# A change to a kernel

A Trainium2 kernel in Tile. Each change is traced through the code before it is run; then its result is given, and at the end why.

## The inputs

From the reference program:

~~~python
D_MODEL = 1024
BATCH = 1
SEQ = 128
DEPTH = 2
DEC_BATCH = 1
DEC_SEQ = 256
PAST_LEN = 128
GRID_W = 64
N_MIXERS = 2
N_S5_LAYERS = (DEPTH + 1) // 2
N_LRU_LAYERS = DEPTH // 2
S5_GROUP = 16
S5_GROUPS = D_MODEL // S5_GROUP
S5_STATE = 64
LRU_WIDTH = D_MODEL
LRU_BLOCKS = 16
LRU_BLOCK = LRU_WIDTH // LRU_BLOCKS
LRU_C = 8.0
CONV_W = 4
CONV_LEFT = 2
D_FF = 2816
ALPHA = (2.0 * DEPTH) ** 0.25
BETA = (8.0 * DEPTH) ** -0.25
LN_EPS = 1e-5
F32 = jnp.float32
kernel_name = "hybrid_s5_rglru_macaron_diffusion_step"
~~~

The reference program's inputs, by name, type and shape:

~~~text
x_prompt: float32 [1, 128, 1024]
x_sample: float32 [1, 256, 1024]
c: float32 [1, 1024]
state_s5: float32 [1, 1, 2, 2, 64, 64]
state_lru: float32 [1, 1, 2, 1024]
c_ctx: float32 [1024]
ada_w: float32 [2, 1024, 9216]
ada_b: float32 [2, 9216]
ln_g: float32 [2, 3, 1024]
ln_b: float32 [2, 3, 1024]
ffn_w_up: float32 [2, 2, 1024, 5632]
ffn_w_down: float32 [2, 2, 2816, 1024]
s5_w_in: float32 [1, 1024, 1024]
s5_a_re: float32 [1, 2, 64, 64]
s5_a_im: float32 [1, 2, 64, 64]
s5_log_dt: float32 [1, 2, 64]
s5_b_re: float32 [1, 64, 64, 16]
s5_b_im: float32 [1, 64, 64, 16]
s5_c_re: float32 [1, 64, 16, 64]
s5_c_im: float32 [1, 64, 16, 64]
s5_d: float32 [1, 1024]
s5_w_glu: float32 [1, 1024, 2048]
lru_w_in: float32 [1, 1024, 2048]
lru_conv_w: float32 [1, 4, 1024]
lru_conv_b: float32 [1, 1024]
lru_w_a: float32 [1, 2, 16, 64, 64]
lru_b_a: float32 [1, 2, 1024]
lru_w_x: float32 [1, 2, 16, 64, 64]
lru_b_x: float32 [1, 2, 1024]
lru_lambda: float32 [1, 2, 1024]
lru_w_out: float32 [1, 1024, 1024]
~~~

## The kernel

This version passes the check below. Parts that the changes do not touch are left out, as marked.

~~~python
from contextlib import ExitStack
import numpy as np
import concourse.bass as bass
from concourse import mybir
F32 = mybir.dt.float32
F32R = mybir.dt.float32r
I32 = mybir.dt.int32
ET = mybir.EngineType
AF = mybir.ActivationFunctionType
OP = mybir.AluOpType
PSUM = bass.MemoryType.PSUM
DRAM = bass.MemoryType.DRAM
D = 1024
NP, NS = 128, 256
N = NP + NS
KT = 8
FT = 22
ALPHA = 4.0 ** 0.25
EPS = 1e-5
Q = 8
NC_ = 49
ADA_BUFS = 3
NX = N + 4
CP = 64
LAG = 18
COLS = ((0, NP, 0), (NP, N, 1))
def vw(t, off, dims, p0=0, np_=None):
    ps, n = t.ap[0]
    n = n if np_ is None else np_
    return bass.AP(t.tensor, t.offset + p0 * ps + off, [[ps, n]] + [list(d) for d in dims])
def backbone(ctx, tc, a, o):
    nc = tc.nc
    V, S, G, PE = nc.vector, nc.scalar, nc.gpsimd, nc.tensor
    def pool(name, bufs=1, **k):
        return ctx.enter_context(tc.tile_pool(name=name, bufs=bufs, **k))
    def phase(st, name, side="left"):
        return st.enter_context(tc.tile_pool(name=name, bufs=1, side=side, reuse_waits="tile"))
    const = pool("const")
    rawp = pool("raw", 7)
    hip = pool("hi", 5)
    lop = pool("lo", 5)
    adp = pool("ada")
    evp = pool("ev", 2)
    act = pool("act")
    scr = pool("scr", 2)
    sml = pool("sml", 2)
    dram = pool("dram", space=DRAM)
    mmp = pool("mm", 6, space=PSUM)
    aux = pool("aux", 2, space=PSUM)
    def psum():
        return mmp.tile([128, 512], F32, name="mm", tag="mm")
    def psaux():
        return aux.tile([128, 512], F32, name="aux", tag="aux")
    def wtile():
        return scr.tile([128, N], F32, name="w", tag="w", bufs=4)
    cond = const.tile([128, KT, 38], F32, name="cond")
    nc.sync.dma_start(cond, a["cond"])
    mod = {}
    for l in range(2):
        for s in range(3):
            mod[l, s] = const.tile([128, 3, KT, 2], F32, name=f"mod{l}{s}")
    def ada_chunks():
        for l in range(2):
            for s in range(3):
                shift_scale = [[(0, tp), (1, tp)] for tp in range(4)] if (l, s) == (0, 0) else \
                    [[(kind, tp) for tp in range(4)] for kind in (0, 1)]
                for group in shift_scale + [[(2, tp) for tp in range(4)]]:
                    for j in range(len(group)):
                        for kh in range(2):
                            yield l, s, group, j, kh
    ada_todo = list(ada_chunks())
    ada_loaded = []
    ada_done = set()
    ada_acc = [None, None, 0]
    ada_pend = []
    ada_extra = [None, 0, 0]
    def ada_room(pool, bufs):
        assert not any(x[2] for x in ada_loaded)
        ada_extra[:] = pool, bufs, 0
    def ada_load(cap=99, q=nc.gpsimd):
        while ada_todo and len(ada_loaded) < min(cap, ADA_BUFS + ada_extra[1]):
            extra = ada_extra[2] < ada_extra[1]
            pool = ada_extra[0] if extra else adp
            w = pool.tile([128, 4, 256], F32, name="adaw", tag="adaw", bufs=ada_extra[1] if extra else ADA_BUFS)
            ada_extra[2] += extra
            c = ada_todo.pop(0)
            l, s, group, j, kh = c
            kind, tp = group[j]
            q.dma_start(w, a["ada_w"][l, s, kind * 4 + tp, kh])
            ada_loaded.append((c, w, extra))
    def ada_fill(n=1, load=True):
        for _ in range(n):
            if not ada_loaded:
                return
            (l, s, group, j, kh), w, extra = ada_loaded.pop(0)
            ada_extra[2] -= extra
            if kh == 0:
                ada_flush()
                ada_acc[0] = psaux()
            acc = ada_acc[0]
            for q in range(4):
                PE.matmul(acc[32 * q:32 * q + 32, :256], cond[:, kh * 4 + q, 6 - 2 * j:38 - 2 * j], w[:, q, :],
                          start=kh == 0, stop=kh == 1, tile_position=(0, 32 * q))
            if load:
                ada_load()
            if kh == 1:
                if j == 0:
                    ada_acc[1] = evp.tile([128, 256], F32, name="adae", tag="adae")
                    S.activation(ada_acc[1], acc[:, :256], AF.Copy)
                else:
                    V.tensor_tensor(ada_acc[1], ada_acc[1], acc[:, :256], op=OP.add)
                if j == len(group) - 1:
                    ada_pend.append((l, s, group, ada_acc[1]))
    def ada_flush():
        while ada_pend:
            l, s, group, ev = ada_pend.pop(0)
            ps = psaux()
            n = len(group)
            for c in range(2):
                PE.matmul(ps[:, 8 * c:8 * c + 8], ev[:, 128 * c:128 * c + 128], sel, start=True, stop=True)
            t = lambda k, tp: k * 8 + tp * 2
            t0, dt = t(*group[0]), t(*group[1]) - t(*group[0])
            V.tensor_tensor(vw(mod[l, s], 2 * t0, [[2, 2], [2 * dt, n], [1, 2]]), vw(ps, 0, [[8, 2], [2, n], [1, 2]]),
                            vw(ada_b, (l * 3 + s) * 24 + t0, [[1, 2], [dt, n], [0, 2]]), op=OP.add)
            ada_done.update((l, s, *x) for x in group)
    def ada_need(l, s, kinds=(0, 1, 2), tps=range(4)):
        while True:
            need = [x for x in ((l, s, k, t) for k in kinds for t in tps) if x not in ada_done]
            if not need:
                return
            if any((l, s, *x) in need for p in ada_pend for x in p[2] if p[:2] == (l, s)) or not ada_loaded:
                ada_flush()
            else:
                ada_fill(load=ada_extra[0] is None)
                if ada_extra[0] is not None:
                    ada_load(len(ada_loaded) + len(ada_todo) - 128, q=nc.sync)
    def load_const(name):
        t = const.tile(list(a[name].shape), F32, name="c_" + name)
        nc.sync.dma_start(t, a[name])
        return t
    fst = ExitStack()
    ada_room(phase(fst, "ada0"), 6)
    ada_load(4, nc.sync)
    sel = load_const("sel")
    ada_b = load_const("ada_b")
    S.activation(cond, cond, AF.Silu)
    r = act.tile([128, KT, N], F32, name="r")
    def load_x(*ks):
        for k in ks:
            nc.sync.dma_start(r[:, k, :], a["x"][k])
    load_x(0, 1)
    posr = load_const("posr")
    ones = const.tile([128, 128], F32, name="ones")
    G.memset(ones, 1.0)
    zero = const.tile([1, 32], F32R, name="zero")
    G.memset(zero.bitcast(F32), 0.0)
    omean = const.tile([128, 1], F32, name="omean")
    G.memset(omean, 1.0 / D)
    hh = act.tile([128, KT, 392], F32R, name="hh")
    hl = act.tile([128, KT, 392], F32R, name="hl")
    lag = const.tile([128, 6, KT], F32, name="lag")
    lab = const.tile([128, 6, KT], F32, name="lab")
    def fetched(src, n):
        raw = rawp.tile([128, 1024], F32, name="raw", tag="raw")
        nc.sync.dma_start(raw[:, :n], src)
        return raw
    def split_raw(raw, n, E=S):
        hi = hip.tile([128, 1024], F32R, name="hi", tag="hi")
        lo = lop.tile([128, 1024], F32R, name="lo", tag="lo")
        if E is S:
            S.activation(hi[:, :n], raw[:, :n], AF.Copy)
        else:
            E.tensor_copy(hi[:, :n], raw[:, :n])
        V.tensor_tensor(lo[:, :n], raw[:, :n], hi[:, :n], op=OP.subtract)
        return hi, lo
    def stream(src, n):
        return split_raw(fetched(src, n), n)
    def mm3(ps, w, c, xh, xl, start, stop):
        hi, lo = w
        PE.matmul(ps, hi[:, c:c + 128], xh, start=start, stop=False)
        PE.matmul(ps, hi[:, c:c + 128], xl, start=False, stop=False)
        PE.matmul(ps, lo[:, c:c + 128], xh, start=False, stop=stop)
    def load_pairs(srcs):
        return [[stream(src[:, kh * 1024:kh * 1024 + 1024], 1024) for src in srcs] for kh in range(2)]
    def pairs(w, n, xh, xl, at={}):
        ps = [(psum(), psum()) for _ in w[0]]
        for k in range(KT):
            if k in at:
                at[k]()
            for i, t in enumerate(w[k // 4]):
                for ag in range(2):
                    mm3(ps[i][ag][:, :n], t, k % 4 * 256 + ag * 128, xh[:, k, :n], xl[:, k, :n], k == 0, k == KT - 1)
        return ps
    def load_singles(srcs):
        return [stream(src, 1024) for src in srcs]
    def singles(w, n, xh, xl, at={}):
        ps = [psum() for _ in w]
        for k in range(KT):
            if k in at:
                at[k]()
            for i, t in enumerate(w):
                mm3(ps[i][:, :n], t, k * 128, xh[:, k, :n], xl[:, k, :n], k == 0, k == KT - 1)
        return ps
    def params(i, t0=0, t1=KT, out=None):
        m = mod[divmod(i, 3)]
        if out is None:
            out = (sml.tile([128, KT, 2], F32, name="gs", tag="gs"), sml.tile([128, KT, 2], F32, name="bs", tag="bs"))
# ... lines 208 to 217 left out
    def split_act(src, k, n):
        S.activation(hh[:, k, :n], src, AF.Copy)
        V.tensor_tensor(hl[:, k, :n], src, hh[:, k, :n], op=OP.subtract)
    def modulate(k, gs, bs):
        h = wtile()
        for c0, c1, g in COLS:
            S.activation(h[:, c0:c1], r[:, k, c0:c1], AF.Identity, bias=bs[:, k, g:g + 1], scale=gs[:, k, g:g + 1])
        split_act(h, k, N)
    class Norm:
        def __init__(self, i):
            self.i = i
            self.sums = (scr.tile([128, N], F32, name="sum1", tag="sum1", bufs=1),
                         scr.tile([128, N], F32, name="sum2", tag="sum2", bufs=1))
            self.st = ExitStack()
            if i < 5:
                ada_need(*divmod(i + 1, 3), kinds=(0, 1))
                self.gs, self.bs = params(i + 1)
                pp = phase(self.st, f"pre{i}", side="right")
                self.ph = pp.tile([128, KT, NX], F32R, name="ph")
                self.pl = pp.tile([128, KT, NX], F32R, name="pl")
                for j, t in enumerate((self.gs, self.bs)):
                    hi, lo = (x[:, :, N + 2 * j:N + 2 * j + 2] for x in (self.ph, self.pl))
                    S.activation(hi, t, AF.Copy)
                    V.tensor_tensor(lo, t, hi, op=OP.subtract)
        def add(self, m):
            s1, s2 = self.sums
# ... lines 244 to 251 left out
            if self.i < 5:
# ... lines 253 to 256 left out
                V.tensor_tensor(self.pl[:, m, :N], w, self.ph[:, m, :N], op=OP.subtract)
        def pre(self, load, group, srcs, n, then):
            w = [load(srcs[j:j + n]) for j in range(0, len(srcs), n)]
            ps = group(w[0], NX, self.ph, self.pl, {4: self.stats})
            for j, x in enumerate(w[1:]):
                ps = ps + group(x, NX, self.ph, self.pl, {} if j else {2: self.spread})
            nxt = load(then)
            self.rest()
            return ps, nxt
        def stats(self):
            st = psaux()
            for j in range(2):
                for c in range(3):
                    PE.matmul(st[:, j * 3 + c:j * 3 + c + 1], self.sums[j][:, 128 * c:128 * c + 128], omean,
                              start=True, stop=True)
            t = lambda n, w=3: sml.tile([128, w], F32, name=n, tag=n)
            mv, t3, y3, nv, nm = t("mv", 6), t("t3"), t("y3"), t("nv"), t("nm")
# ... lines 274 to 286 left out
        def spread(self):
            y3, nm = self.y3, self.nm
            self.rs = scr.tile([128, N], F32, name="rs", tag="rs", bufs=1)
            self.ms = scr.tile([128, N], F32, name="ms", tag="ms", bufs=1)
            for j, (v, dst) in enumerate(((y3, self.rs), (nm, self.ms))):
                dg = wtile()
                for c in range(3):
                    V.tensor_scalar(dg[:, c * 128:c * 128 + 128], ident, v[:, c:c + 1], None, op0=OP.mult)
                ps = psaux()
                PE.matmul(ps[:, :N], ones, dg, start=True, stop=True)
                S.activation(dst, ps[:, :N], AF.Copy)
        def rest(self):
            i = self.i
            for k in range(KT):
                V.tensor_tensor(r[:, k, :], r[:, k, :], self.rs, op=OP.mult)
                V.tensor_tensor(r[:, k, :], r[:, k, :], self.ms, op=OP.add)
                modulate(k, self.gs, self.bs)
                G.tensor_scalar(r[:, k, :], r[:, k, :], lag[:, i, k:k + 1], lab[:, i, k:k + 1],
                                op0=OP.mult, op1=OP.add)
        def final(self):
            i = self.i
            for k in range(KT):
                E = G if k in (2, 5) else V
                E.tensor_tensor(r[:, k, :], r[:, k, :], self.rs, op=OP.mult)
                E.tensor_tensor(r[:, k, :], r[:, k, :], self.ms, op=OP.add)
                y = wtile()
                S.activation(y, r[:, k, :], AF.Identity, bias=ln_b[:, i, k:k + 1], scale=ln_g[:, i, k:k + 1])
                nc.sync.dma_start(o["y"][k], y)
        def apply(self, ps):
            gw = sml.tile([128, 4], F32, name="gw", tag="gw", bufs=4)
            V.tensor_copy(gw, ps[:, N:NX])
            t = wtile()
            V.tensor_tensor(t, ps[:, :N], self.rs, op=OP.mult)
            for c0, c1, g in COLS:
                V.scalar_tensor_tensor(t[:, c0:c1], self.ms[:, c0:c1], gw[:, g:g + 1], t[:, c0:c1],
                                       op0=OP.mult, op1=OP.add)
            return t, (gw[:, 2:3], gw[:, 3:4])
        def close(self):
            self.st.close()
    def ffn(i, splits, prev, side, before_last=None, first=None):
# ... lines 327 to 329 left out
        gate = sml.tile([128, KT, 2], F32, name="gate", tag="gate")
        nf0 = sum(splits[:1])
        zs = []
        def finish(z):
            zh = zp.tile([128, N], F32R, name="zh", tag="zh", bufs=max(splits))
            zl = zp.tile([128, N], F32R, name="zl", tag="zl", bufs=max(splits))
            S.activation(zh, z, AF.Copy)
            V.tensor_tensor(zl, z, zh, op=OP.subtract)
            zs.append((zh, zl))
        def evac(pa, pg):
            sl = scr.tile([128, N], F32, name="sl", tag="sl")
            z = wtile()
            S.activation(sl, pg[:, :N], AF.Silu)
            V.tensor_tensor(z, sl, pa[:, :N], op=OP.mult)
            finish(z)
        def evac_pre(pa, pg):
            sl = scr.tile([128, N], F32, name="sl", tag="sl")
            tg, bg = prev.apply(pg)
            ta, ba = prev.apply(pa)
            for c0, c1, g in COLS:
                S.activation(sl[:, c0:c1], tg[:, c0:c1], AF.Silu, bias=bg[g])
            for c0, c1, g in COLS:
                V.scalar_tensor_tensor(ta[:, c0:c1], ta[:, c0:c1], ba[g], sl[:, c0:c1], op0=OP.add, op1=OP.mult)
            finish(ta)
        with ExitStack() as st:
            f0 = 0
            up = lambda f: a["up"][l, s, f]
            for si, nf in enumerate(splits):
                zs.clear()
                f = f0
                if si == 0:
                    if prev is None:
                        f = 3
                        pss = first(lambda kh: [stream(up(j)[:, kh * 1024:kh * 1024 + 1024], 1024) for j in range(f)])
# ... lines 364 to 366 left out
                    else:
                        zp = phase(st, f"z{i}")
                        f = 2
                        pss, w = prev.pre(load_pairs, pairs, [up(j) for j in range(f)], 1, [up(f)])
                        for ps in pss:
                            evac_pre(*ps)
# ... lines 373 to 381 left out
                if si == last:
                    if before_last is not None:
                        before_last()
                    norm = Norm(i)
                for m in range(KT):
                    ps = psum()
                    ws = [stream(a["down"][l, s, m, :, (f0 + k0) * 128:(f0 + min(k0 + 8, nf)) * 128],
                                 (min(k0 + 8, nf) - k0) * 128) for k0 in range(0, nf, 8)]
# ... lines 390 to 400 left out
    etd = dram.tile([16, 128, 1024], F32, name="etd")
    gd = dram.tile([16, 128, 1024], F32, name="gd")
    kd = dram.tile([2048, 240], F32, name="kd")
    td = dram.tile([128, 64, 128], F32, name="td")
    ud = dram.tile([KT, Q, 16, 8, NC_], F32, name="ud")
    yd = dram.tile([KT, Q, 16, 8, NC_], F32, name="yd")
    a8 = const.tile([128, 2, 2, 64], F32, name="a8")
    PI2 = (1.5703125, 4.837512969970703125e-4, 7.54978995489188e-8)
    MAGIC = 12582912.0
    def vexp(out, x, k, p):
        V.tensor_scalar(x, x, -87.0, 88.0, op0=OP.max, op1=OP.min)
        V.tensor_scalar(k, x, 1.4426950408889634, MAGIC, op0=OP.mult, op1=OP.add)
        V.tensor_scalar(k, k, MAGIC, None, op0=OP.subtract)
# ... lines 414 to 419 left out
        V.tensor_tensor(p, p, x, op=OP.mult)
        V.tensor_tensor(p, p, x, op=OP.mult)
        V.tensor_tensor(p, p, x, op=OP.add)
        V.tensor_scalar(p, p, 1.0, None, op0=OP.add)
        V.tensor_scalar(k, k, MAGIC + 127.0, None, op0=OP.add)
        V.tensor_scalar(k.bitcast(I32), k.bitcast(I32), 23, None, op0=OP.logical_shift_left)
        V.tensor_tensor(out, p, k, op=OP.mult)
    def s5_tables(gp_):
        par = gp_.tile([128, 192], F32, name="s5par")
        nc.sync.dma_start(par, a["s5a"])
        dsk = gp_.tile([128, 16], F32, name="s5dsk")
        nc.sync.dma_start(dsk, a["s5d"])
        mask = gp_.tile([128, 16], F32, name="s5mask")
        nc.sync.dma_start(mask, a["s5mask"])
        are, aim, ldt = par[:, 0:64], par[:, 64:128], par[:, 128:192]
        dt, mag, ang, kq, rr, z, sn, cs, t0, t1 = [gp_.tile([128, 64], F32, name=f"s5t{j}") for j in range(10)]
        vexp(dt, ldt, t0, t1)
        V.tensor_tensor(z, dt, are, op=OP.mult)
        vexp(mag, z, t0, t1)
        V.tensor_tensor(ang, dt, aim, op=OP.mult)
        yield
        V.tensor_scalar(t0, ang, 2.0 / np.pi, MAGIC, op0=OP.mult, op1=OP.add)
        V.tensor_scalar(kq, t0, MAGIC, None, op0=OP.subtract)
# ... lines 443 to 445 left out
        V.tensor_tensor(z, rr, rr, op=OP.mult)
        V.tensor_scalar(t0, z, -1.9515295891e-4, 8.3321608736e-3, op0=OP.mult, op1=OP.add)
        V.tensor_tensor(t0, t0, z, op=OP.mult)
        V.scalar_tensor_tensor(t0, t0, -1.6666654611e-1, z, op0=OP.add, op1=OP.mult)
        V.tensor_tensor(t0, t0, rr, op=OP.mult)
        V.tensor_tensor(sn, t0, rr, op=OP.add)
        V.tensor_scalar(t0, z, 2.443315711809948e-5, -1.388731625493765e-3, op0=OP.mult, op1=OP.add)
        V.tensor_tensor(t0, t0, z, op=OP.mult)
        V.scalar_tensor_tensor(t0, t0, 4.166664568298827e-2, z, op0=OP.add, op1=OP.mult)
        V.tensor_tensor(t0, t0, z, op=OP.mult)
        V.scalar_tensor_tensor(t0, z, -0.5, t0, op0=OP.mult, op1=OP.add)
        V.tensor_scalar(cs, t0, 1.0, None, op0=OP.add)
        V.tensor_scalar(t0, kq, 0.25, -0.375, op0=OP.mult, op1=OP.add)
        V.tensor_scalar(t0, t0, MAGIC, None, op0=OP.add)
        V.tensor_scalar(t0, t0, MAGIC, None, op0=OP.subtract)
        V.scalar_tensor_tensor(kq, t0, -4.0, kq, op0=OP.mult, op1=OP.add)
        V.tensor_scalar(t0, kq, 2.0, None, op0=OP.is_equal)
        V.tensor_scalar(t1, kq, 0.0, None, op0=OP.is_equal)
        V.tensor_tensor(t1, t1, t0, op=OP.subtract)
        V.tensor_scalar(t0, kq, 3.0, None, op0=OP.is_equal)
        V.tensor_scalar(ang, kq, 1.0, None, op0=OP.is_equal)
        V.tensor_tensor(ang, ang, t0, op=OP.subtract)
        V.tensor_tensor(rr, sn, t1, op=OP.mult)
        V.tensor_tensor(z, cs, ang, op=OP.mult)
        V.tensor_tensor(rr, rr, z, op=OP.add)
        V.tensor_tensor(z, cs, t1, op=OP.mult)
        V.tensor_tensor(t0, sn, ang, op=OP.mult)
        V.tensor_tensor(z, z, t0, op=OP.subtract)
        pw = gp_.tile([128, 2, 9, 64], F32, name="s5pw", tag="gch", bufs=2)
# ... lines 475 to 479 left out
        tp = gp_.tile([128, 2, 640], F32, name="s5tp")
        tq = gp_.tile([128, 640], F32, name="s5tq")
        def cmul(outr, outi, ar, ai, br, bi, dims):
            p = [vw(tp, j * 640, dims) for j in range(2)]
            V.tensor_tensor(p[0], ar, br, op=OP.mult)
            V.tensor_tensor(p[1], ai, bi, op=OP.mult)
            V.tensor_tensor(outr, p[0], p[1], op=OP.subtract)
            V.tensor_tensor(p[0], ar, bi, op=OP.mult)
            V.tensor_tensor(p[1], ai, br, op=OP.mult)
            V.tensor_tensor(outi, p[0], p[1], op=OP.add)
        for h in (1, 2, 4):
            P = lambda ri, e: vw(pw, ri * 576 + e * 64, [[64, h], [1, 64]])
            B = lambda ri: vw(pw, ri * 576 + h * 64, [[0, h], [1, 64]])
            cmul(P(0, h + 1), P(1, h + 1), P(0, 1), P(1, 1), B(0), B(1), [[64, h], [1, 64]])
        V.tensor_tensor(t0, are, are, op=OP.mult)
        V.tensor_tensor(t1, aim, aim, op=OP.mult)
        V.tensor_tensor(t0, t0, t1, op=OP.add)
# ... lines 497 to 499 left out
        V.tensor_tensor(t0, mag, are, op=OP.mult)
        V.tensor_tensor(t1, ang, aim, op=OP.mult)
        V.tensor_tensor(t0, t0, t1, op=OP.add)
        V.tensor_tensor(sn, t0, dt, op=OP.mult)
        V.tensor_tensor(t0, ang, are, op=OP.mult)
        V.tensor_tensor(t1, mag, aim, op=OP.mult)
        V.tensor_tensor(t0, t0, t1, op=OP.subtract)
        V.tensor_tensor(cs, t0, dt, op=OP.mult)
# ... lines 508 to 511 left out
        pe = gp_.tile([128, 2, 8, 64], F32, name="s5pe")
        pg = gp_.tile([128, 2, 10, 64], F32, name="s5pg")
# ... lines 514 to 521 left out
        def build_e(ch):
            g0 = ch * 4
            bc = gp_.tile([128, 4, 64], F32, name="s5bc", tag="bc", bufs=2)
            nc.sync.dma_start(bc, a["s5bc"][ch])
            ncr = gp_.tile([128, 64], F32, name="s5ncr", tag="ncr")
            V.tensor_scalar(ncr, bc[:, 2, :], -1.0, None, op0=OP.mult)
            bb = gp_.tile([128, 2, 80], F32, name="s5bb", tag="bb", bufs=2)
# ... lines 529 to 533 left out
            E = gp_.tile([128, 4, 2, 128], F32, name="s5E", tag="ech")
# ... lines 535 to 539 left out
        def build_g(ch, bc, ncr):
            g0 = ch * 4
            Gt = gp_.tile([128, 4, 2, 160], F32, name="s5G", tag="gch", bufs=2)
# ... lines 543 to 555 left out
        def store_e(ch, E):
            eo = gp_.tile([128, 1024], F32, name="s5eo", tag="eo")
            for j in range(2):
                pt = psum()
                for b in range(4):
                    PE.transpose(pt[:, b * 128:b * 128 + 128], E[:, j * 2 + b // 2, b % 2, :], ident)
                S.activation(eo[:, j * 512:j * 512 + 512], pt, AF.Copy)
                yield
            nc.gpsimd.dma_start(etd[ch], eo)
        def taps(ch, bb, Gt):
            kx = (psum(), psum())
            for ri in range(2):
                for d in range(2):
# ... lines 569 to 572 left out
            ks = gp_.tile([128, 240], F32, name="s5ks", tag="ks")
# ... lines 574 to 593 left out
            nc.gpsimd.dma_start(td[16 * s:16 * s + 16],
                                kd.rearrange("(g j) c -> j g c", j=32)[0:16, :, (7 - s) * 16:(7 - s) * 16 + 128])
        yield
    gen = [None]
    def beside(slots, limit, soon=0):
        n = limit - 144 + len(ada_todo) + len(ada_loaded)
        c = [0, 0]
        def side():
            c[0] += 1
            if gen[0] is None and c[0] > slots:
                return
            if c[1] < n and (c[0] * n >= (c[1] + 1) * slots or c[1] < soon and c[0] % 2 == 0):
                c[1] += 1
                ada_fill()
            elif gen[0] is not None:
                with tc.high_priority(offset=-120):
                    next(gen[0], None)
        return side
    est = ExitStack()
    early = []
    def s5(i, prev):
        l, s3 = divmod(i, 3)
        with ExitStack() as st:
            sa = phase(st, "s5a")
            Ut = sa.tile([128, 64 * NC_ + 16], F32, name="s5U")
            G.memset(Ut[:, 64 * NC_:], 0.0)
            U = Ut[:, :64 * NC_].rearrange("p (g c) -> p g c", c=NC_)
            ucols = lambda g: Ut[:, g * NC_:g * NC_ + CP]
            def stage():
                return sa.tile([128, Q, NC_], F32, name="s5stg", tag="stg", bufs=3)
            by_channel = lambda d, m: d[m].rearrange("t j g c -> (j g) t c")
            by_place = lambda d, m: d[m].rearrange("t j g c -> (t j) (g c)")
            sin = lambda m: a["s5in"][m // 2, :, (m % 2) * 1024:(m % 2) * 1024 + 1024]
            nxt = [None]
            def proj(h, pre):
                if pre:
                    ps, nxt[0] = prev.pre(load_singles, singles, [sin(j) for j in range(4)], 2, [sin(4), sin(5)])
                else:
                    ps = singles(nxt[0], N, hh, hl) + singles(load_singles([sin(6), sin(7)]), N, hh, hl)
                for m in range(4 * h, 4 * h + 4):
                    j = m % 4
                    stg = stage()
                    G.memset(stg[:, :, 16:17], 0.0)
                    if pre:
                        t, b = prev.apply(ps[j])
                    else:
                        t, b = ps[j], (0.0, None)
                    inp = t[:, 0:128].rearrange("p (c t) -> p t c", t=Q)
                    ins = t[:, 128:384].rearrange("p (c t) -> p t c", t=Q)
                    V.tensor_scalar(stg[:, :, 0:16], inp, b[0], None, op0=OP.add)
                    if pre:
                        S.activation(stg[:, :, 17:49], ins, AF.Identity, bias=b[1])
                    else:
                        S.activation(stg[:, :, 17:49], ins, AF.Copy)
                    nc.gpsimd.dma_start(by_channel(ud, m), stg)
                    for q in ((m - 1, m) if m % 2 else ()):
                        nc.gpsimd.dma_start(U[:, q * 8:q * 8 + 8, :].rearrange("p g c -> p (g c)"), by_place(ud, q))
            proj(0, True)
            prev.close()
            with ExitStack() as st2:
                sp = phase(st2, "s5b")
                init = sp.tile([128, 128], F32, name="s5init")
                nc.gpsimd.dma_start(init, a["s5s0"])
                sb = sp.tile([128, 50, 2, 64], F32, name="s5sb")
                G.memset(sb[:, 0], 0.0)
                def on_act(o, i):
                    S.activation(o, i, AF.Copy)
                def inputs(b):
                    if b < 4:
                        et = early[b]
                    else:
                        et = rawp.tile([128, 1024], F32, name="raw", tag="raw")
                        nc.sync.dma_start(et, etd[b])
                    px = psum()
                    for g in range(4):
                        for ri in range(2):
                            j = g * 2 + ri
                            PE.matmul(px[:, j * CP:j * CP + CP], et[:, j * 128:j * 128 + 128],
                                      ucols(b * 4 + g), start=True, stop=True)
                    src = lambda c0, n, d: vw(px, c0, [[2 * CP, 4], [CP, 2], [1, n]], 64 * d, 64)
                    dst = lambda s0, dr, n, d: vw(sb, s0 * 128 + b * 4, [[1, 4], [64, 2], [128 * dr, n]], 64 * d, 64)
                    on_act(dst(1, 1, NC_, 0), src(0, NC_, 0))
                    copy = V.tensor_copy if b < 6 else on_act
                    copy(dst(16, -1, 16, 1), src(0, 16, 1))
                    copy(dst(49, -1, 32, 1), src(17, 32, 1))
                def steps(E, g0, n):
                    for k in range(32):
                        f0, ns = (k, 2) if k < 16 else (17 + k, 1)
                        av = lambda j: vw(a8, j * 128 + g0, [[0, ns], [64, 2], [1, n]])
                        sv = lambda o, d: vw(sb, f0 * 128 + g0 + o, [[17 * 128, ns], [d, 2], [1, n]])
                        new = wtile if E is V else (lambda: sp.tile([128, 4 * n], F32, name="s5p", tag="p", bufs=2))
                        p1, p2 = (vw(new(), 0, [[2 * n, ns], [n, 2], [1, n]]) for _ in range(2))
                        yield E.tensor_tensor(p1, av(0), sv(0, 64), op=OP.mult)
                        yield E.tensor_tensor(p2, av(1), sv(64, -64), op=OP.mult)
                        yield E.tensor_tensor(sv(128, 64), sv(128, 64), p1, op=OP.add)
                        yield E.tensor_tensor(sv(128, 64), sv(128, 64), p2, op=OP.add)
                al = {}
                def align(copy, m, c0, n, s0, dr, d):
                    copy(vw(al[m], c0 * 16, [[16, n], [8, 2], [1, 8]], 64 * d, 64),
                         vw(sb, s0 * 128 + m * 8, [[128 * dr, n], [64, 2], [1, 8]], 64 * d, 64))
                def direct(m):
                    py = psum() if m < 6 else psaux()
                    tt = rawp.tile([128, 1024], F32, name="raw", tag="raw")
                    nc.sync.dma_start(tt.rearrange("p (g c) -> p g c", c=128), td[:, m * 8:m * 8 + 8, :])
                    PE.matmul(py, vw(zero, 0, [[0, 128]]), vw(zero, 0, [[0, 512]]), start=True, stop=False)
                    for g in range(8):
                        PE.matmul(py[:, g * CP:g * CP + CP], tt[:, g * 128:g * 128 + 128],
                                  ucols(m * 8 + g), start=False, stop=False)
                    return py
                def outputs(m, py):
                    gt = [rawp.tile([128, 1024], F32, name="raw", tag="raw") for _ in range(2)]
                    for j in range(2):
                        nc.sync.dma_start(gt[j], gd[m * 2 + j])
                    for g in range(8):
                        for ri in range(2):
                            c0 = ((g % 4) * 2 + ri) * 128
                            PE.matmul(py[:, g * CP:g * CP + CP], gt[g // 4][:, c0:c0 + 128],
                                      vw(al[m], ri * 8 + g, [[16, CP]]), start=False, stop=g == 7 and ri == 1)
                    Y = sp.tile([128, 8, NC_], F32, name="s5Y", tag="Y", bufs=3)
                    S.activation(Y, vw(py, 0, [[CP, 8], [1, NC_]]), AF.Gelu_apprx_tanh)
                    nc.scalar.dma_start(by_place(yd, m), Y.rearrange("p g c -> p (g c)"))
                def fetch(m):
                    yc = stage()
                    nc.gpsimd.dma_start(yc, by_channel(yd, m))
                    return yc.rearrange("p t c -> p (t c)")
                with tc.manual_schedule(engines={ET.Pool}):
                    proj(1, False)
                    with tc.manual_schedule(engines={ET.DVE, ET.Activation}):
                        py, yc = {}, {}
                        def first_part(m):
                            align(on_act, m, 0, 34, 0, 1, 0)
                            align(on_act, m, 0, 16, 15, -1, 1)
                        def second_part(m):
                            align(on_act, m, 34, 15, 34, 1, 0)
                            align(on_act, m, 16, 33, 49, -1, 1)
                        def split(m, e):
                            if e == 0:
                                S.activation(hh[:, m, :392], yc[m], AF.Copy)
                            else:
                                V.tensor_tensor(hl[:, m, :392], yc[m], hh[:, m, :392], op=OP.subtract)
                        blocks = ((V, 0, 24), (G, 24, 12), (V, 36, 28))
                        for b in range(16):
                            inputs(b)
                            for _, g0, n in blocks:
                                if b * 4 + 4 == g0 + n:
                                    part = lambda t, o: vw(t, o + g0, [[64, 2], [1, n]])
                                    on_act(part(sb, 17 * 128), part(init, 0))
                        for m in range(8):
                            p_, tag = ((hip, "hi"), (lop, "lo"))[m % 2]
                            al[m] = p_.tile([128, 1024], F32R, name="al", tag=tag).bitcast(F32)
                            V.memset(al[m][:, NC_ * 16:], 0.0)
                        for m in range(8):
                            py[m] = direct(m)
                        first, second, third = (steps(*x) for x in blocks)
                        for j in range(128 + 4 * LAG):
                            if j < 128:
                                next(first)
                            if j >= 4 * LAG:
                                next(third)
                        for _ in second:
                            pass
                        f, s_, y = first_part, second_part, lambda m: outputs(m, py[m])
                        for part, m in ((f, 0), (f, 1), (f, 2), (s_, 0), (s_, 1), (y, 0), (s_, 2), (f, 3), (f, 4), (y, 1),
                                        (f, 5), (f, 6), (f, 7), (y, 2), (s_, 3), (s_, 4), (y, 3), (s_, 5), (s_, 6),
                                        (y, 4), (s_, 7), (y, 5), (y, 6), (y, 7)):
                            part(m)
                            if part is y:
                                if m > 0:
                                    yc[m - 1] = fetch(m - 1)
                                if m > 2:
                                    split(m - 3, 0)
                                    split(m - 3, 1)
                        nc.gpsimd.dma_start(o["s5"], sb[:, 16])
                        yc[7] = fetch(7)
                        for m in range(5, 8):
                            split(m, 0)
                            split(m, 1)
        est.close()
        gate = mod[l, s3][:, 2]
        with ExitStack() as st:
            sg_ = phase(st, "s5g")
            norm = None
            def evac(m, pa, pg):
                sg = sg_.tile([128, 392], F32, name="sg", tag="sg", bufs=2)
                S.activation(sg, pg[:, :392], AF.Sigmoid)
                V.tensor_tensor(sg, sg, pa[:, :392], op=OP.mult)
                for c0, cn, k0, g in ((0, 16, 0, 0), (128, 32, 17, 1)):
                    rv = vw(r, m * N + c0, [[Q, cn], [1, Q]])
                    V.scalar_tensor_tensor(rv, vw(sg, k0, [[1, cn], [NC_, Q]]), gate[:, m, g:g + 1], rv,
                                           op0=OP.mult, op1=OP.add)
            side = beside(8 + 4 * 2, 64)
            for m0, n, ks in ((0, 3, range(8)), (3, 1, (0, 2, 4, 6)), (4, 1, (0, 2, 4, 6)), (5, 1, ()), (6, 1, ()), (7, 1, ())):
                w = load_pairs([a["s5glu"][m0 + j] for j in range(n)])
                pss = pairs(w, 392, hh, hl, {k: side for k in ks})
                if m0 == 0:
                    ada_need(l, s3)
                if m0 == 4:
                    norm = Norm(i)
                for j, ps in enumerate(pss):
                    evac(m0 + j, *ps)
                for m in {4: (0, 1, 2), 5: (3, 4), 6: (5, 6), 7: (7,)}.get(m0, ()):
                    norm.add(m)
        return norm
    lrp = {}
    lst = ExitStack()
    def lru_params():
        lp = phase(lst, "lrup", side="right")
        par = lp.tile([128, 4, 2, KT], F32, name="lpar")
        nc.sync.dma_start(par, a["lrupar"])
        cw = lp.tile([128, 5, KT], F32, name="lcw")
        nc.sync.dma_start(cw, a["lruconv"])
        lam = par[:, 0]
        t = [lp.tile([128, 2, KT], F32, name=f"lt{j}") for j in range(4)]
        s4, n8 = lp.tile([128, 2, KT], F32, name="ls4"), lp.tile([128, 2, KT], F32, name="ln8")
        V.tensor_scalar(t[0], lam, -1.0, None, op0=OP.mult)
        V.tensor_tensor(t[1], lam, t[0], op=OP.min)
        vexp(t[1], t[1], t[2], t[3])
        V.tensor_scalar(t[2], t[1], 2.0, None, op0=OP.add)
        V.reciprocal(t[2], t[2])
        V.tensor_tensor(t[1], t[1], t[2], op=OP.mult)
        V.tensor_tensor(t[2], t[1], t[1], op=OP.mult)
# ... lines 815 to 818 left out
        V.tensor_tensor(t[3], t[3], t[1], op=OP.mult)
        V.tensor_scalar(t[0], t[0], 0.0, None, op0=OP.max)
        V.scalar_tensor_tensor(t[0], t[3], 2.0, t[0], op0=OP.mult, op1=OP.add)
        V.tensor_scalar(s4, t[0], 4.0, None, op0=OP.mult)
        V.tensor_scalar(n8, t[0], -8.0, None, op0=OP.mult)
        lrp.update(par=par, cw=cw, s4=s4, n8=n8)
    def lru(i, prev):
# ... lines 826 to 830 left out
        xc = la.tile([128, KT, N], F32, name="lxc")
        gt = la.tile([128, KT, N], F32, name="lgt")
        fin = la.tile([128, 2, KT], F32, name="lfin")
        lin = lambda m: a["lruin"][m // 2, :, (m % 2) * 1024:(m % 2) * 1024 + 1024]
        lout = lambda m: a["lruout"][m // 2, :, (m % 2) * 1024:(m % 2) * 1024 + 1024]
        def conv(m, t, b=None):
            if b is not None:
                for c0, c1, g in COLS:
                    S.activation(t[:, c0:c1], t[:, c0:c1], AF.Identity, bias=b[g])
            S.activation(xc[:, m], t[:, :N], AF.Identity, bias=cw[:, 4, m:m + 1], scale=cw[:, 2, m:m + 1])
        def taps(m, t):
            x = xc[:, m]
            for k in (0, 1, 3):
                for c0, c1, _ in COLS:
                    lo, hi = c0 + max(0, 2 - k), c1 - max(0, k - 2)
                    V.scalar_tensor_tensor(x[:, lo:hi], t[:, lo + k - 2:hi + k - 2], cw[:, k, m:m + 1], x[:, lo:hi],
                                           op0=OP.mult, op1=OP.add)
        R, GI, W, LW = {}, {}, {}, {}
        def gate_weights(m):
            LW[m] = rawp.tile([128, 2, 2, 2, 128], F32, name="raw", tag="raw")
            nc.sync.dma_start(LW[m], a["lruw"][m])
        def gates(mm):
            for d in range(2):
                R[mm, d] = lb.tile([128, N], F32, name="lR", tag="lR", bufs=11)
                GI[mm, d] = lb.tile([128, N], F32, name="lG", tag="lG", bufs=11)
                for ax, (dst, bias) in enumerate(((R[mm, d], ba), (GI[mm, d], bx))):
                    ps = psum()
                    PE.matmul(ps[:, :N], LW[mm // 2][:, mm % 2, d, ax, :], xc[:, mm], start=True, stop=True)
                    S.activation(dst, ps[:, :N], AF.Sigmoid, bias=bias[:, d, mm:mm + 1])
            for d in range(2):
                G.tensor_tensor(GI[mm, d], GI[mm, d], xc[:, mm], op=OP.mult)
        def decay(mm):
            for d in range(2):
                W[mm, d] = lb.tile([128, N], F32, name="lW", tag="lW", bufs=5) if d else xc[:, mm]
                A = R[mm, d]
                S.activation(W[mm, d], A, AF.Tanh, scale=s4[:, d, mm:mm + 1])
            for d in range(2):
                A = R[mm, d]
                S.activation(A, A, AF.Exp, scale=n8[:, d, mm:mm + 1])
        def root(mm):
            for d in range(2):
                S.activation(W[mm, d], W[mm, d], AF.Sqrt)
        def scan(mm, E=V):
# ... lines 874 to 888 left out
        def out_split(mm):
            split_act(gt[:, mm, :], mm, N)
        def gelu(m0, ps):
            for j, p in enumerate(ps):
                S.activation(gt[:, m0 - 8 + j, :], p[:, :N], AF.Gelu_apprx_tanh)
        def two(raws):
            return [split_raw(x, 1024, G) for x in raws]
        ps, w = prev.pre(load_singles, singles, [lin(j) for j in range(4)], 2, [lin(j) for j in range(4, 8)])
        raw = lambda m: fetched(lin(m) if m < 16 else lout(m - 16), 1024)
        prod = lambda w: singles(w, N, hh, hl)
        with tc.manual_schedule(engines={ET.DVE, ET.Activation}):
# ... lines 900 to 918 left out
            lb = phase(st, "lrub")
            r10.append(raw(11))
            for j in range(2):
                conv(4 + j, ps45[j])
# ... lines 923 to 929 left out
            gates(1)
            ada_fill(2)
            for j in range(2):
                taps(6 + j, ps67[j])
# ... lines 934 to 955 left out
            gates(5)
            ada_fill(2)
            r16 = [raw(j) for j in range(16, 20)]
            gates(6)
# ... lines 960 to 980 left out
            out_split(4)
            scan(6, G)
            out_split(5)
            scan(7)
            out_split(6)
            out_split(7)
        nc.sync.dma_start(o["lru"], fin)
        st.close()
        lst.close()
        gate = mod[l, s3][:, 2]
        ada_need(l, s3)
        norm = None
        ws = [w16, load_singles([lout(4)])]
        for m0, n in ((0, 4), (4, 1), (5, 1), (6, 1), (7, 1)):
            psm = singles(ws.pop(0), N, hh, hl, {} if m0 else {k: lambda: ada_fill(2) for k in (4, 5, 6)})
            if m0 + n < 7:
                ws.append(load_singles([lout(m0 + n + 1)]))
            if norm is None:
                norm = Norm(i)
            for j, ps in enumerate(psm):
                m = m0 + j
                for c0, c1, g in COLS:
                    V.scalar_tensor_tensor(r[:, m, c0:c1], ps[:, c0:c1], gate[:, m, g:g + 1], r[:, m, c0:c1],
                                           op0=OP.mult, op1=OP.add)
                norm.add(m)
        return norm
    gst = ExitStack()
    def gen_done():
        for _ in gen[0]:
            pass
        gen[0] = None
        gst.close()
        ep = phase(est, "s5e", side="right")
        for b in range(4):
            early.append(ep.tile([128, 1024], F32, name=f"s5e{b}"))
            nc.sync.dma_start(early[b], etd[b])
    out = [None]
    def enter(tp):
        ada_need(0, 0, (0, 1), (tp,))
        out[0] = params(0, 2 * tp, 2 * tp + 2, out[0])
        for k in (2 * tp, 2 * tp + 1):
            v = r[:, k, NP:N].rearrange("p (a b) -> p a b", b=64)
            pos = vw(posr, k * 4, [[1, 4], [0, 64]]) if k < 4 else vw(posc[0], (k - 4) * 64, [[0, 4], [1, 64]])
            V.tensor_tensor(v, v, pos, op=OP.add)
            modulate(k, *out[0])
            V.tensor_scalar(r[:, k, :], r[:, k, :], ALPHA, None, op0=OP.mult)
    def first(load):
        w = [load(0), None]
        load_x(2, 3)
        ada_load(8, nc.sync)
        at = {0: lambda: enter(0), 1: lambda: enter(1), 3: lambda: enter(2), 5: lambda: enter(3)}
        load_x(4, 5, 6, 7)
        posc.append(load_const("posc"))
        w[1] = load(1)
        for t, n in ((ident, "ident"), (ln_g, "ln_g"), (ln_b, "ln_b")):
            nc.sync.dma_start(t, a[n])
        ps = pairs(w, N, hh, hl, at)
        ada_room(None, 0)
        ada_load()
        fst.close()
        return ps
    posc = []
    ident = const.tile([128, 128], F32, name="c_ident")
    ln_g = const.tile([128, 6, KT], F32, name="c_ln_g")
    ln_b = const.tile([128, 6, KT], F32, name="c_ln_b")
    with tc.manual_schedule(engines={ET.PE}):
        gen[0] = s5_tables(phase(gst, "s5gen", side="right"))
        norm = ffn(0, (8, 7, 7), None, beside(125, 44, 9), gen_done, first)
        V.tensor_scalar(lag, ln_g, ALPHA, None, op0=OP.mult)
        V.tensor_scalar(lab, ln_b, ALPHA, None, op0=OP.mult)
        norm = s5(1, norm)
# ... lines 1052 to 1058 left out
def _layout(inp):
    f = lambda k: np.asarray(inp[k])
    A = {}
# ... lines 1062 to 1113 left out
_OUTS = {"y": (KT, 128, N), "s5": (128, 2, 64), "lru": (128, 2, KT)}
def kernel(**inputs):
    import concourse.bacc as _bacc
    import concourse.tile as _tile
    from concourse.bass_utils import run_bass_kernel_spmd as _run
    nc = _bacc.Bacc("TRN2", target_bir_lowering=False, num_devices=1)
    arrays = {"in_" + k: v for k, v in _layout(inputs).items()}
    a = {k[3:]: nc.dram_tensor(k, v.shape, F32, kind="ExternalInput").ap() for k, v in arrays.items()}
    o = {k: nc.dram_tensor("out_" + k, s, F32, kind="ExternalOutput").ap() for k, s in _OUTS.items()}
# ... lines 1123 to 1133 left out
~~~

## The check

Each version is built for the chip and then run in the instruction-level simulator with its race detector on. The run must end, and the outputs must be finite and agree with the reference within bounds. A version can fail by a data race, a semaphore race, a deadlock, NaN or inf, wrong values, a read of memory that it has not written, or a refusal by the build. The simulator fills memory that was never written with NaN and refuses most reads of bytes that still belong to an earlier tile. Tile gives a tile its slot at its first write; tiles of one tag take their slots in the order in which the code first writes them, while other ready work may be reordered; a deadlock over slots is found when the kernel is built. The race detector takes semaphore waits and drains, with what follows from them, as order. Queue order serves between TensorE's matmuls and transposes, except in the row-tile case below; on another engine it does not order a compute instruction's write after an earlier compute instruction's read, whatever the distance. It also counts as data races, when nothing orders them, two engines on one PSUM bank and 32-partition quadrant, reads included; two matmuls from different row tiles of one tiling mode into one bank and quadrant; and two Pool instructions in which different Q7 cores both read or both write the same 16 partitions, the cores being counted from each operand's start partition. A wait on an engine's compute instruction covers its earlier compute instructions. Most reads of SBUF or PSUM bytes last written under another tensor's name are refused, padding included.

## Change 1, to the kernel above

~~~diff
--- before.py
+++ after.py
@@ -22,7 +22,7 @@
 ADA_BUFS = 3
 NX = N + 4
 CP = 64
-LAG = 18
+LAG = 26
 COLS = ((0, NP, 0), (NP, N, 1))
 def vw(t, off, dims, p0=0, np_=None):
     ps, n = t.ap[0]
@@ -88,15 +88,15 @@
             kind, tp = group[j]
             q.dma_start(w, a["ada_w"][l, s, kind * 4 + tp, kh])
             ada_loaded.append((c, w, extra))
-    def ada_fill(n=1, load=True):
+    def ada_fill(n=1, load=True, bank=psaux):
         for _ in range(n):
             if not ada_loaded:
                 return
             (l, s, group, j, kh), w, extra = ada_loaded.pop(0)
             ada_extra[2] -= extra
             if kh == 0:
-                ada_flush()
-                ada_acc[0] = psaux()
+                ada_flush(bank)
+                ada_acc[0] = bank()
             acc = ada_acc[0]
             for q in range(4):
                 PE.matmul(acc[32 * q:32 * q + 32, :256], cond[:, kh * 4 + q, 6 - 2 * j:38 - 2 * j], w[:, q, :],
@@ -111,10 +111,10 @@
                     V.tensor_tensor(ada_acc[1], ada_acc[1], acc[:, :256], op=OP.add)
                 if j == len(group) - 1:
                     ada_pend.append((l, s, group, ada_acc[1]))
-    def ada_flush():
+    def ada_flush(bank=psaux):
         while ada_pend:
             l, s, group, ev = ada_pend.pop(0)
-            ps = psaux()
+            ps = bank()
             n = len(group)
             for c in range(2):
                 PE.matmul(ps[:, 8 * c:8 * c + 8], ev[:, 128 * c:128 * c + 128], sel, start=True, stop=True)
@@ -625,7 +625,7 @@
             by_place = lambda d, m: d[m].rearrange("t j g c -> (t j) (g c)")
             sin = lambda m: a["s5in"][m // 2, :, (m % 2) * 1024:(m % 2) * 1024 + 1024]
             nxt = [None]
-            def proj(h, pre):
+            def proj(h, pre, before_last=None):
                 if pre:
                     ps, nxt[0] = prev.pre(load_singles, singles, [sin(j) for j in range(4)], 2, [sin(4), sin(5)])
                 else:
@@ -646,6 +646,8 @@
                     else:
                         S.activation(stg[:, :, 17:49], ins, AF.Copy)
                     nc.gpsimd.dma_start(by_channel(ud, m), stg)
+                    if m == 4 * h + 3 and before_last is not None:
+                        before_last()
                     for q in ((m - 1, m) if m % 2 else ()):
                         nc.gpsimd.dma_start(U[:, q * 8:q * 8 + 8, :].rearrange("p g c -> p (g c)"), by_place(ud, q))
             proj(0, True)
@@ -688,6 +690,11 @@
                         yield E.tensor_tensor(sv(128, 64), sv(128, 64), p1, op=OP.add)
                         yield E.tensor_tensor(sv(128, 64), sv(128, 64), p2, op=OP.add)
                 al = {}
+                def al_tiles():
+                    for m in range(8):
+                        p_, tag = ((hip, "hi"), (lop, "lo"))[m % 2]
+                        al[m] = p_.tile([128, 1024], F32R, name="al", tag=tag).bitcast(F32)
+                        G.memset(al[m][:, NC_ * 16:], 0.0)
                 def align(copy, m, c0, n, s0, dr, d):
                     copy(vw(al[m], c0 * 16, [[16, n], [8, 2], [1, 8]], 64 * d, 64),
                          vw(sb, s0 * 128 + m * 8, [[128 * dr, n], [64, 2], [1, 8]], 64 * d, 64))
@@ -717,7 +724,7 @@
                     nc.gpsimd.dma_start(yc, by_channel(yd, m))
                     return yc.rearrange("p t c -> p (t c)")
                 with tc.manual_schedule(engines={ET.Pool}):
-                    proj(1, False)
+                    proj(1, False, al_tiles)
                     with tc.manual_schedule(engines={ET.DVE, ET.Activation}):
                         py, yc = {}, {}
                         def first_part(m):
@@ -731,7 +738,7 @@
                                 S.activation(hh[:, m, :392], yc[m], AF.Copy)
                             else:
                                 V.tensor_tensor(hl[:, m, :392], yc[m], hh[:, m, :392], op=OP.subtract)
-                        blocks = ((V, 0, 24), (G, 24, 12), (V, 36, 28))
+                        blocks = ((V, 0, 24), (G, 24, 16), (V, 40, 24))
                         for b in range(16):
                             inputs(b)
                             for _, g0, n in blocks:
@@ -739,11 +746,9 @@
                                     part = lambda t, o: vw(t, o + g0, [[64, 2], [1, n]])
                                     on_act(part(sb, 17 * 128), part(init, 0))
                         for m in range(8):
-                            p_, tag = ((hip, "hi"), (lop, "lo"))[m % 2]
-                            al[m] = p_.tile([128, 1024], F32R, name="al", tag=tag).bitcast(F32)
-                            V.memset(al[m][:, NC_ * 16:], 0.0)
-                        for m in range(8):
                             py[m] = direct(m)
+                        ada_room(early[4], 4)
+                        ada_load(q=nc.sync)
                         first, second, third = (steps(*x) for x in blocks)
                         for j in range(128 + 4 * LAG):
                             if j < 128:
@@ -754,8 +759,8 @@
                             pass
                         f, s_, y = first_part, second_part, lambda m: outputs(m, py[m])
                         for part, m in ((f, 0), (f, 1), (f, 2), (s_, 0), (s_, 1), (y, 0), (s_, 2), (f, 3), (f, 4), (y, 1),
-                                        (f, 5), (f, 6), (f, 7), (y, 2), (s_, 3), (s_, 4), (y, 3), (s_, 5), (s_, 6),
-                                        (y, 4), (s_, 7), (y, 5), (y, 6), (y, 7)):
+                                        (s_, 3), (y, 2), (f, 5), (s_, 4), (y, 3), (f, 6), (f, 7), (s_, 5), (y, 4),
+                                        (s_, 6), (y, 5), (s_, 7), (y, 6), (y, 7)):
                             part(m)
                             if part is y:
                                 if m > 0:
@@ -763,12 +768,16 @@
                                 if m > 2:
                                     split(m - 3, 0)
                                     split(m - 3, 1)
+                                if m in (2, 4):
+                                    ada_fill({2: 4, 4: 3}[m], False, psum)
                         nc.gpsimd.dma_start(o["s5"], sb[:, 16])
                         yc[7] = fetch(7)
                         for m in range(5, 8):
                             split(m, 0)
                             split(m, 1)
+        ada_room(None, 0)
         est.close()
+        ada_load()
         gate = mod[l, s3][:, 2]
         with ExitStack() as st:
             sg_ = phase(st, "s5g")
@@ -1012,8 +1021,9 @@
         gst.close()
         ep = phase(est, "s5e", side="right")
         for b in range(4):
-            early.append(ep.tile([128, 1024], F32, name=f"s5e{b}"))
+            early.append(ep.tile([128, 1024], F32, name="s5e", tag="adaw", bufs=4))
             nc.sync.dma_start(early[b], etd[b])
+        early.append(ep)
     out = [None]
     def enter(tp):
         ada_need(0, 0, (0, 1), (tp,))
~~~

### Trace

1. The diff in order.
 - `LAG` 18 to 26: moves the start of the third step block on DVE.
 - `ada_fill` and `ada_flush` take `bank`: the accumulator and the flush tile can come from tag "mm" (6 PSUM slots) instead of "aux" (2).
 - `proj` takes `before_last`, called at m = 7 after the store to `ud`.
 - `al_tiles` moves the eight `al` tiles (tags "hi", "lo") and their tail memsets from DVE to Pool.
 - `blocks` become widths 24, 16, 24.
 - After the `direct` loop: `ada_room(early[4], 4)` and `ada_load(q=nc.sync)`, using tag "adaw" of the "s5e" pool.
 - The align/output list is reordered; `ada_fill(4)` and `ada_fill(3)` with `load=False, bank=psum` come after y2 and y4.
 - `ada_room(None, 0)` before `est.close()`, `ada_load()` after.
 - The early tiles share tag "adaw", bufs 4; the pool is appended as `early[4]`.

2. `LAG` and blocks. Is any step lost? The loop has 128 + 104 = 232 trips. `first` runs for j = 0..127 and `third` for j = 104..231, 128 each, matching 32 k times 4 yields. Since 104 is divisible by 4, both start a k on the same trip, so at most four "w" tiles are live against bufs=4. Seeds fire where b*4+4 is 24, 40 or 64, so at b = 5, 9 and 15: all three. The Pool scratch is 4*16 = 64 floats per tile, and the pattern `[[2n,ns],[n,2],[1,n]]` ends at 63. Columns 0..23, 24..39 and 40..63 are disjoint.

3. `al` on Pool. Who holds the slots? Tag "hi" has 5; projection 1 uses four hi and four lo weights, released by matmuls that come earlier in code. The memset covers columns 784..1023 of an SBUF tile, legal on GpSimd. Align writes c = 0..48, columns 0..783. The matmul operand `[[16, CP]]` with offset up to 15 ends at 63*16+15 = 1023, so every byte is written under the same tile. The memset's tail and align's range are disjoint, and Tile makes the PE read wait for the Pool write.

4. The reordered list. Every m must go f, s_, y: f3 precedes s_3 and y2 follows s_2; f5 precedes s_5, y4 follows s_5 only in position and needs s_4, which is earlier; f6 and f7 precede s_6 and s_7. All eight of each appear. `split(m-3)` still follows `fetch(m-3)`, made at y(m-2).

5. Tag "adaw" in the "s5e" pool. Early tiles are 1024 floats, ada tiles 4*256 floats: same bytes. Four ada tiles take slots freed by `inputs(0..3)`, which are earlier in PE order. `ada_load` stops at 3 + 4 = 7 loaded; with 3 in hand it adds four extras. Fills of 4 and 3 with `load=False` drain all seven, so the assert in `ada_room(None, 0)` holds.

6. PSUM during the fills. `py[0..5]` hold all six mm slots and `py[6..7]` both aux slots, which explains `bank=psum`. After y2 three mm slots are free. Four chunks open at most a few accumulators, each read by ACT or DVE at its kh = 1 chunk. After y4 five are free, and a flush tile plus an accumulator fits.

7. What parity do seven fills leave? Each accumulator spans two chunks: `if kh == 0` takes it, `if kh == 1` reads it. Chunk totals: `ada_chunks` gives 24 per (l, s), 144 in all. `enter` consumes 16. `beside(125, 44, 9)` is evaluated before any fill, so n = 44 - 144 + 144 = 44, which gives 60 if its slots all run. Some of the `side` calls lie in left-out parts of `ffn`, so the number needs a second argument.

8. Parity from the passing code. An odd count on entry to `s5` would leave an open accumulator in aux, whose reader comes only at the next fill. The old `s5` has no fill before `direct(6)` and `direct(7)`, which need both aux slots. Under `with tc.manual_schedule(engines={ET.PE})` the PE keeps code order, so that version would have stuck. It passes; the count on entry is even. Adding 7 makes it odd.

9. Following the count 60: fills at y2 take chunks 60..63, fills at y4 take 64, 65 and 66. Chunk 66 has kh = 0: `ada_acc[0] = bank()` takes an mm slot, written with `start=True`. Chunk 67, which carries `stop` and the evacuation, is not filled here. The slot stays held.

10. Next mm users: `pairs(w, 392, hh, hl, ...)` with n = 3 makes `[(psum(), psum()) for _ in w[0]]`, three pairs, so six tiles of tag "mm". All six are first written at k = 0 and stay live until `evac`, after k = 7. Five slots are available. Can `side` at k = 0 close the accumulator first? `beside(16, 64)` gives n = 64 - 67 = -3, so it never fills. In general, a fill at k = 0 needs `1 * n >= 16`, a count of at most 48 after the seven; `Norm(0)` already forces 40 before, so only an entry count of exactly 40 would escape, against the 60 from the printed numbers.

11. Then the sixth tile's first matmul at k = 0 (i = 2, ag = 1) waits for the release of the chunk 66 accumulator. Its reader needs chunk 67's matmuls, later in the fixed PE order behind the waiting one. The evacuations of the other five tiles need their k = 7 matmuls, also behind it. `ada_need(l, s3)` and `Norm(i)` come after `pairs` in code. The cycle is closed.

12. Weighing. The scan, the align order, the Pool memsets and the shared "adaw" slots close. The open half-accumulator in tag "mm" against a six-tile `pairs` is a cycle on every schedule, because the PE order is manual; it is met while slots are allocated. The forecast is a deadlock over PSUM slots, found when the kernel is built.

Verdict before the run: it deadlocks (chance of passing: 6 in 100).

### Result

The version deadlocked.

~~~text
DeadlockException: Deadlock detected!
Tile adaw_7001 (needed by I-7002, InstDMACopy from kernel.py::89) is waiting for a slot of tag 'adaw' (without tag= or offset=, a tile's tag is its name) of pool 'ada' (bufs=3); all of that tag's slots are held by adaw_5930, adaw_5932, adaw_5934.
Tile mm_5980 (needed by I-5996, InstMatmult from kernel.py::180) is waiting for a slot of tag 'mm' (without tag= or offset=, a tile's tag is its name) of pool 'mm' (bufs=6); all of that tag's slots are held by mm_5826, mm_5975, mm_5976, mm_5977, mm_5978, mm_5979.
Tile hi_5971 (needed by I-5973, InstActivation from kernel.py::171) is waiting for a slot of tag 'hi' (without tag= or offset=, a tile's tag is its name) of pool 'hi' (bufs=5); all of that tag's slots are held by hi_5941, hi_5947, hi_5953, hi_5959, hi_5965.
Tile raw_6401 (needed by I-6402, InstDMACopy from kernel.py::165) is waiting for a slot of tag 'raw' (without tag= or offset=, a tile's tag is its name) of pool 'raw' (bufs=7); all of that tag's slots are held by raw_5969, raw_6140, raw_6146, raw_6207, raw_6213, raw_6316, raw_6322.
If the tiles on a line above must be live at the same time, raise bufs= for their tag or give some of them another tag.
  line 1133, in kernel: with _tile.TileContext(nc) as tc:
~~~

## Trying a fix

Steps 9 to 11 found it: mm_5980 is the sixth `pairs` tile, and mm_5826 the accumulator chunk 66 leaves open after seven fills. One repair is to supply an even count and leave no extra loaded; six loads (three plus three) and fills of 4 and 2 do both.

~~~diff
--- before.py
+++ after.py
@@ -749,5 +749,5 @@
                             py[m] = direct(m)
                         ada_room(early[4], 4)
-                        ada_load(q=nc.sync)
+                        ada_load(6, q=nc.sync)
                         first, second, third = (steps(*x) for x in blocks)
                         for j in range(128 + 4 * LAG):
@@ -770,5 +770,5 @@
                                     split(m - 3, 1)
                                 if m in (2, 4):
-                                    ada_fill({2: 4, 4: 3}[m], False, psum)
+                                    ada_fill({2: 4, 4: 2}[m], False, psum)
                         nc.gpsimd.dma_start(o["s5"], sb[:, 16])
                         yc[7] = fetch(7)
~~~

From 60, the fills take chunks 60 to 65, and chunk 65 closes the last accumulator, so `pairs` finds six slots. The three extras are drained and the assert holds. `beside(16, 64)` then gives -2 and never fills; `Norm(1)` finds its 64 chunks done and flushed by chunk 64. The risk is a later fault that the deadlock hid, above all in the left-out lines, whose fill limits now start from 66 instead of 64. A pass is likely. Chance of passing: 82 in 100.

The patched version passed the check.

The run confirms that the patched version builds and agrees with the reference; it was not run on a chip. The patch cures the fault, and gives up one of the seven added fills and one of the four extra loads. The entry count 60, and with it the chunk numbers, rests partly on left-out `ffn` lines; the pass does not prove that number. The two edits were tested only together; by the code, the load cap of 6 alone would already end the fills at six, since `ada_fill` returns when `ada_loaded` is empty.

## Why change 1 failed

An accumulator taken at `if kh == 0` is read only at `if kh == 1`. A run of fills that ends on kh = 0 therefore keeps its PSUM slot until a later fill. Where the PE order is fixed by `tc.manual_schedule(engines={ET.PE})`, code that needs every slot of that tag first cannot proceed. The rule comes from the code and the message. Before the change no fill took its accumulator from tag "mm", which protected `pairs`.

On a chip. The build stops while the instructions are being ordered, so no program exists and nothing reaches a chip.

The trace in hindsight. The forecast of a deadlock was right. Steps 8 to 11 decided it, and they hold. The count of 60 in step 7 rested on `ffn` lines partly left out; step 8 replaced it with parity inferred from the passing version. The result settles the doubt in step 10 about an entry count of 40: no fill freed the slot in time. The patched version keeps the `al` tiles on Pool, the new order list and the shared "adaw" slots, and its pass bears out step 12 about them for this check.

To carry over. When fills that open an accumulator on one chunk and close it on the next are moved to another PSUM tag, check that their number ends on a closing chunk before code that needs every slot of that tag under a fixed PE order.
